# A change to a kernel

A Trainium2 kernel in raw Bass. Each change is traced through the code before it is run; then its result is given, and at the end why.

## The inputs

From the reference program:

~~~python
D_MODEL = 2048
BATCH = 1
SEQ = 256
DEPTH = 1
CTX_LEN = 256
GRID_W = 64
N_DIR = 2
MIX_WIDTH = D_MODEL
GLA_HEADS = 4
GLA_WIDTH = MIX_WIDTH // 2
GLA_DV = GLA_WIDTH // GLA_HEADS
GLA_DK = GLA_DV // 2
GLA_LR = 16
GLA_NORMALIZER = 16.0
MLSTM_HEADS = 4
MLSTM_WIDTH = MIX_WIDTH - GLA_WIDTH
MLSTM_DV = MLSTM_WIDTH // MLSTM_HEADS
MLSTM_DK = MLSTM_DV // 2
CHUNK = 64
D_FF = 128 * ((8 * D_MODEL // 3 + 127) // 128)
CONV_K = 3
EPS = 1e-6
PROJ_SIZES = (GLA_HEADS * GLA_DK, GLA_HEADS * GLA_DK, GLA_WIDTH, GLA_WIDTH, GLA_LR,
              MLSTM_HEADS * MLSTM_DK, MLSTM_HEADS * MLSTM_DK, MLSTM_WIDTH, MLSTM_WIDTH,
              N_DIR * 2 * MLSTM_HEADS)
PROJ_WIDTH = sum(PROJ_SIZES)
PROJ_SPLITS = tuple(int(s) for s in np.cumsum(PROJ_SIZES)[:-1])
DEPTH_2 = 2
PLE_DIM = 256
POOL_EXPAND = 2
E_POOL = POOL_EXPAND * D_MODEL
POOL_WINDOWS = (2, 4, 8, 16)
N_POOL_GROUPS = len(POOL_WINDOWS)
G_POOL = E_POOL // N_POOL_GROUPS
N_HEADS = D_MODEL // 128
V_DIM = 128
def setup_inputs(seed=0):
    out = dict(first_inputs(seed))
    for name, value in second_inputs(seed + 1).items():
        if name != "x":
            out[name + "_2"] = value
    return out
def setup_inputs(seed=0):
    import zlib
    import numpy as np
    out = dict(_drawn_inputs(seed))
    spreads = {}
    factors = {'mlstm_g_norm': 3.092,
     'conv_b': 8.0,
     'post_norm_2': 2.855,
     'pool_scale_2': 3.519,
     'mla_q_norm_2': 6.518,
     'mla_kv_norm_2': 4.033,
     'ple_norm_2': 23.098}
    for name, (base, spread) in spreads.items():
        noise = np.random.default_rng([zlib.crc32(name.encode()), seed]).standard_normal(out[name].shape)
        drawn = base * np.exp(spread * noise) if base else spread * noise
        out[name] = __import__('jax').numpy.asarray(drawn.astype(out[name].dtype))
    for name, factor in factors.items():
        out[name] = (out[name] * factor).astype(out[name].dtype)
    return out
~~~

## The kernel

This version passes the check below. Parts that the changes do not touch are left out, as marked.

~~~python
from contextlib import ExitStack
import numpy as np
import concourse.bass as bass
from concourse import mybir
F32 = mybir.dt.float32
F32R = mybir.dt.float32r
I32 = mybir.dt.int32
I8 = mybir.dt.int8
ALU = mybir.AluOpType
ACT = mybir.ActivationFunctionType
AX = mybir.AxisListType.X
P = 128
D = 2048
KD = D // P
T = 256
HEADS = 4
DK, DV = 128, 256
FF = 5504
KF = FF // P
EPS = 1e-6
NEG = -1e30
GRID_W = 64
GRID_H = T // GRID_W
WINDOWS = (2, 4, 8, 16)
POOL = 4096
NH = 16
SM_SCALE = (128 + 64) ** -0.5
LEVELS = (128, 64, 32, 16, 8, 4, 2, 1)
BLOCKS = 16
SLOT = BLOCKS * P
RING, PAIR = 4, 2
PHASES = [("mod", 96, 0), ("lr", 1, 1), ("key", 8, 8), ("value", 16, 16), ("query", 8, 8),
          ("gate", 16, 16), ("mix_out", 16, 16), ("up", 2 * KF, 2 * KF), ("down", KF, 0),
          ("pool_in", 64, 64), ("group", 16, 16), ("pool_out", 32, 0), ("proj0", 2, 2),
          ("plegate0", 16, 16), ("mla_in", 26, 26), ("uq", 6, 6), ("uk", 4, 4), ("uv", 4, 4),
          ("mla_out", 16, 16), ("proj1", 2, 2), ("plegate1", 16, 16)]
BASE, COUNT, EVAC = {}, {}, {}
_s = _e = 0
for _n, _c, _v in PHASES:
    BASE[_n], COUNT[_n], EVAC[_n] = _s, _c, _e
    _s, _e = _s + _c, _e + _v
SLOTS = _s
VEC, _w = {}, 0
for _n, _c in [("c2", 2 * KD), ("b_mod", 96), ("g1", 16), ("g2", 16), ("gfin", 16), ("conv_w", 9 * KF),
               ("conv_b", KF), ("lr_b", 8), ("gla_g", 2), ("ml_g", 2), ("pre0", 16), ("pre1", 16),
               ("post0", 16), ("post1", 16), ("pscale", 32), ("ple0", 16), ("ple1", 16),
               ("q_norm", 4), ("kv_norm", 4), ("gate_b", 2), ("eps", 1), ("invf", 1), ("halfpi", 1),
               ("corr", 64)]:
    VEC[_n] = _w
    _w += _c
NVEC = _w
KB = 1024
TWO_PI = (6.28125, 0.00193500518798828125, float(2 * np.pi - 6.28125 - 0.00193500518798828125))
SHARED = {
    "sum": [(n, 1) for n in ("n1", "n2", "nf", "np", "post0", "ple0", "m", "q", "kv", "post1", "ple1")],
    "root": [(n, 1) for n in ("n1", "n2", "nf", "np", "post0", "ple0", "m", "q", "kv", "post1", "ple1")],
    "ssq": [("n1", 2)] + [(n, 1) for n in ("nf", "np", "post0", "ple0", "ple1")],
    "part": [(n, 4) for n in ("nf", "np", "ple0", "ple1")],
    "squares": [("n1", 2), ("nf", 4), ("np", 4), ("post0", 8), ("ple0", 4), ("ple1", 4)],
    "steps": [("n2", 32), ("m", 32), ("q", 8), ("kv", 8), ("post1", 32)],
}
for _k in ("made", "hi", "x"):
    SHARED[_k] = [("x1", 8), ("y", 4), ("n2", 4), ("np", 4), ("ple0", 4), ("m", 4), ("lat", 2), ("ple1", 4)]
def reached(kind, name, n=0):
    names = [a for a, _ in SHARED[kind]]
    return sum(c for _, c in SHARED[kind][:names.index(name)]) + n
class Steps:
    def __init__(self, eng, sem, base=0):
        self.eng, self.sem, self.base, self.n = eng, sem, base, 0
    def start(self):
        self.eng.wait_ge(self.sem, self.base)
    def done(self, ins):
        ins.then_inc(self.sem, 1)
        self.n += 1
    def wait(self):
        if self.n:
            self.eng.wait_ge(self.sem, self.base + self.n)
def turns(eng, n, tail=0):
    q = max((n - tail) // RING, 0)
    if q > 1:
        with eng.Fori(0, q) as i:
            for r in range(RING):
                yield i, r
    else:
        q = 0
    for j in range(RING * q, n):
        yield j // RING, j % RING
def build(nc, A, out):
    with ExitStack() as ctx:
        sems = {}
        def sem(name):
            if name not in sems:
                sems[name] = ctx.enter_context(nc.semaphore(name))
            return sems[name]
        arena0 = (nc.sbuf_base + 63) // 64 * 64
        ctx.enter_context(nc.sbuf_tensor("arena", [P, (nc.sbuf_usable_end - arena0 - 64) // 4], F32))
        def at(name, cols, kb, dt=F32, rows=P):
            return nc.alloc_sbuf_tensor_at(name, [rows, cols], dt, offset=arena0 + int(kb * KB))
        RAW = [at(f"raw{i}", SLOT, 8 * i) for i in range(RING)]
        HI = [at(f"hi{i}", SLOT, 32 + 8 * i, F32R) for i in range(PAIR)]
        LO = [at(f"lo{i}", SLOT, 48 + 8 * i, F32R) for i in range(PAIR)]
        vec = at("vec", NVEC, 64)
        mods = at("mods", 192, 67.5)
        eye = at("eye", P, 68.25)
        ones = at("ones", P, 68.75)
        ssq = at("ssq", T, 69.25)
        rs = at("rs", T, 70.25)
        amod = at("amod", 3 * KD, 71.25)
        ch = at("ch", 2 * KD, 71.5, F32R)
        cl = at("cl", 2 * KD, 71.625, F32R)
        csil = at("csil", 2 * KD, 71.75)
        W0 = 72
        wk = lambda name, cols, kb, dt=F32, rows=P: at(name, cols, W0 + kb, dt, rows)
        xh, xl = wk("xh", 2 * KD * T, 0, F32R), wk("xl", 2 * KD * T, 32, F32R)
        xf = wk("xf", 2 * KD * T, 64)
        sq = [wk("sq0", KD * T, 96), wk("sq1", KD * T, 112)]
        rsx = wk("rsx", 2 * T, 128)
        ssqx = wk("ssqx", 2 * T, 130)
        K = wk("K", 2 * 8 * T, 64)
        V = wk("V", 4 * 2048, 80)
        zlr = wk("zlr", 2 * T, 112)
        Q = wk("Q", 8 * T, 114)
        gates = wk("gates", 16 * T, 16)
        loga = wk("loga", 8 * 2 * T, 122)
        softp = wk("softp", 8 * 2 * T, 32)
        cumx = wk("cumx", 8 * T, 0)
        cumc = wk("cumc", 8 * T, 8)
        dec = [wk("dec0", 4 * T, 32), wk("dec1", 4 * T, 36)]
        qk = [wk("qk0", 4 * T, 40), wk("qk1", 4 * T, 44)]
        w_lr = wk("w_lr", 8 * P, 138, rows=16)
        att = [wk("att0", 8 * P, 48), wk("att1", 8 * P, 52)]
        cross = [wk("cross0", 4 * P, 56), wk("cross1", 4 * P, 58)]
        kend = wk("kend", 4 * T, 60)
        kend_t = wk("kend_t", 2 * 4 * P, 122)
        state = [wk("state0", 4 * DV, 126), wk("state1", 4 * DV, 130)]
        qb = [wk("qb0", 4 * T, 134), wk("qb1", 4 * T, 138)]
        rep_sel = wk("rep_sel", 8 * P, 142, rows=64)
        lvl = wk("lvl", 2 * 7 * P, 146, I8)
        sel_if = wk("sel_if", P, 148, rows=32)
        osq = wk("osq", 8 * T, 32)
        rgrp = wk("rgrp", 4 * T, 40)
        yf = wk("yf", 16 * T, 48)
        neg_g = wk("neg_g", 8 * T, 0)
        em = wk("em", 8 * T, 8)
        maskn = wk("maskn", 4 * T, 32)
        wgt = [wk("wgt0", 4 * T, 36), wk("wgt1", 4 * T, 40)]
        ri = wk("ri", 2 * T, 122, rows=64)
        rf = wk("rf", 2 * T, 124, rows=64)
        rl = wk("rl", 2 * T, 126, rows=64)
        rg = wk("rg", 2 * T, 128, rows=64)
        rm = wk("rm", 2 * T, 130, rows=64)
        gtok = wk("gtok", 4 * 64, 132)
        rden = [wk("rden0", T, 44), wk("rden1", T, 45)]
        tmpo = wk("tmpo", 2 * T, 46)
        omix = wk("omix", 8 * T, 122)
        yh, yl = wk("yh", 16 * T, 64, F32R), wk("yl", 16 * T, 80, F32R)
        R = wk("R", KD * T, 134)
        tmpx = wk("tmpx", T, 118)
        tn = wk("tn", KD * T, 118)
        x2h, x2l = wk("x2h", KD * T, 86, F32R), wk("x2l", KD * T, 102, F32R)
        hh, hl = wk("hh", KF * T, 0, F32R), wk("hl", KF * T, 43, F32R)
        pad = [wk("pad0", 6 * 66, 118), wk("pad1", 6 * 66, 120)]
        acc = [wk("acc0", T, 122), wk("acc1", T, 123)]
        sil = [wk("sil0", T, 124), wk("sil1", T, 125)]
        ht = [wk("ht0", T, 126), wk("ht1", T, 127)]
        UPW = 16 + T
        pnt = wk("pnt", KD * T, 64)
        xph, xpl = wk("xph", KD * T, 96, F32R), wk("xpl", KD * T, 112, F32R)
        ph, pl = wk("ph", 32 * T, 0, F32R), wk("pl", 32 * T, 32, F32R)
        sg = wk("sg", 32 * T, 64)
        y2h, y2l = wk("y2h", 32 * T, 64, F32R), wk("y2l", 32 * T, 96, F32R)
        up = [wk("up0", UPW, 128), wk("up1", UPW, 129.0625)]
        ws = [wk("ws0", UPW, 130.125), wk("ws1", UPW, 131.1875)]
        pf = wk("pf", T, 132.25)
        gt = [wk("gt0", 2 * T, 128), wk("gt1", 2 * T, 130)]
        O = wk("O", KD * T, 0)
        ot = wk("ot", KD * T, 16)
        pj0 = wk("pj0", KD * T, 32)
        pth0, ptl0, ptr0 = wk("pth0", 2 * T, 48, F32R), wk("ptl0", 2 * T, 50, F32R), wk("ptr0", 2 * T, 52)
        gxh, gxl = wk("gxh", KD * T, 64, F32R), wk("gxl", KD * T, 80, F32R)
        sgt = [wk("sgt0", T, 54), wk("sgt1", T, 55)]
        mnt = wk("mnt", KD * T, 0)
        xmh, xml = wk("xmh", KD * T, 96, F32R), wk("xml", KD * T, 112, F32R)
        ql = wk("ql", 8 * T, 16)
        kpr = wk("kpr", 2 * T, 24)
        kp = wk("kp", 2 * T, 26)
        cs = wk("cs", 2 * T, 28)
        sg2 = wk("sg2", 16 * T, 32)
        lath, latl = wk("lath", 8 * T, 48, F32R), wk("latl", 8 * T, 56, F32R)
        ssqk = wk("ssqk", T, 30)
        rsk = wk("rsk", T, 31)
        qn = wk("qn", 16 * T, 64)
        qp = wk("qp", 8 * T, 16)
        rt = [wk(f"rt{i}", T, 128 + i) for i in range(4)]
        qraw = wk("qraw", 4 * T, 0)
        kn = wk("kn", 16 * T, 96)
        v2 = wk("v2", 2 * 2048, 112)
        tmpq = wk("tmpq", T, 30)
        tmpg = wk("tmpg", T, 53)
        s_ = [wk("s0", 384, 0), wk("s1", 384, 1.5)]
        p_ = [wk("p0", 384, 3), wk("p1", 384, 4.5)]
        pt = [wk("pt0", 384, 6), wk("pt1", 384, 7.5)]
        maska = wk("maska", 384, 9)
        yt = [wk("yt0", T, 11), wk("yt1", T, 12)]
        stat = wk("stat", 16 * 8, 13)
        y3h, y3l = wk("y3h", 16 * T, 48, F32R), wk("y3l", 16 * T, 80, F32R)
        pj1 = wk("pj1", KD * T, 16)
        ot1 = wk("ot1", KD * T, 32)
        fxh, fxl = wk("fxh", KD * T, 96, F32R), wk("fxl", KD * T, 112, F32R)
        pth1, ptl1, ptr1 = wk("pth1", 2 * T, 128, F32R), wk("ptl1", 2 * T, 130, F32R), wk("ptr1", 2 * T, 132)
        post = wk("post", T, 86, I32)
        ang = [wk(f"ang{i}", T, 87 + i) for i in range(4)]
        PS = [ctx.enter_context(nc.psum_tensor(f"ps{i}", [P, 512], F32)) for i in range(8)]
        raw_loaded = [sem(f"raw_loaded{i}") for i in range(RING)]
        hi_ready, lo_ready = sem("hi_ready"), sem("lo_ready")
        slot_used = sem("slot_used")
        evacuated = sem("evacuated")
        def v(name, j=0, n=1):
            return vec[:, bass.ds(VEC[name] + j, n)] if not isinstance(j, int) else \
                vec[:, VEC[name] + j:VEC[name] + j + n]
        def blk(t, j, n=1):
            return t[:, bass.ds(j * T, n * T)] if not isinstance(j, int) else t[:, j * T:(j + n) * T]
        def where(phase, i, r):
            return BASE[phase] + RING * i + r
        block = ctx.enter_context(nc.Block())
        @block.sync
        def _(sp):
            def load(s, i, r):
                if not isinstance(s, int) or s >= RING:
                    sp.wait_ge(lo_ready, 2 * s - 2 * RING + 2)
                sp.dma_start(RAW[r][:, :], A["weights"][bass.ds(s, 1)].rearrange("a p n -> (a p) n")
                             if not isinstance(s, int) else A["weights"][s]).then_inc(raw_loaded[r], 16)
            for r in range(RING):
                load(r, 0, r)
            turns_ = SLOTS // RING
            with sp.Fori(1, turns_) as i:
                for r in range(RING):
                    load(i * RING + r, i, r)
            for s in range(turns_ * RING, SLOTS):
                load(s, 0, s % RING)
            sp.wait_ge(sem("gate1_used"), 1 + KD)
            sp.dma_start(out, R[:, :]).then_inc(sem("stored"), 16)
            sp.wait_ge(sem("stored"), 16)
        @block.scalar
        def _(act):
            def split(phase, i, r, ahead=2):
                t = where(phase, i, r) + ahead
                if isinstance(t, int) and t >= SLOTS:
                    return
                p = BASE[phase] + r + ahead
                act.wait_ge(raw_loaded[p % RING], 16 * (i + p // RING + 1))
                if not isinstance(t, int) or t >= 2:
                    act.wait_ge(slot_used, t - 1)
                for h in range(2):
                    c = slice(h * SLOT // 2, (h + 1) * SLOT // 2)
                    act.activation(HI[p % PAIR][:, c], RAW[p % RING][:, c], ACT.Copy).then_inc(hi_ready, 1)
            def round_hi(name, dst, src, quads=4):
                for q in range(quads):
                    act.wait_ge(sem("operand_made"), reached("made", name, q + 1))
                    act.activation(blk(dst, 4 * q, 4), blk(src, 4 * q, 4), ACT.Copy).then_inc(sem("operand_hi"), 1)
            def root(name, dst, src, n):
                act.wait_ge(sem("norm_sum"), reached("sum", name, 1))
                act.activation(dst, src, ACT.Sqrt, bias=v("eps"), scale=1.0 / n).then_inc(sem("norm_root"), 1)
            def square(name, dst, src, quads=4):
                for q in range(quads):
                    act.wait_ge(sem("part_ready"), reached("part", name, q + 1))
                    act.activation(blk(dst, 4 * q, 4), blk(src, 4 * q, 4), ACT.Square).then_inc(sem("squares_ready"), 1)
            act.dma_start(vec[:, :], A["vec"]).then_inc(sem("vec_loaded"), 16)
            act.dma_start(eye[:, :], A["eye"]).then_inc(sem("eye_loaded"), 16)
            act.dma_start(xf[:, :], A["xt"]).then_inc(sem("x_loaded"), 16)
            for dst, name in ((lvl, "lvl"), (rep_sel, "rep_sel"), (sel_if, "sel_if"), (w_lr, "w_lr")):
                act.dma_start(dst[:, :], A[name]).then_inc(sem("tables_loaded"), 16)
            act.wait_ge(sem("vec_loaded"), 16)
            act.activation(csil[:, :], v("c2", 0, 2 * KD), ACT.Silu).then_inc(sem("c_act"), 1)
            act.wait_ge(sem("c_act"), 1)
            act.activation(ch[:, :], csil[:, :], ACT.Copy).then_inc(sem("c_hi"), 1)
            split("mod", 0, -2)
            split("mod", 0, -1)
            act.wait_ge(sem("x_loaded"), 16)
            for s in range(2):
                act.activation(sq[s][:, :], blk(xf, KD * s, KD), ACT.Square).then_inc(sem("squares_ready"), 1)
            root("n1", rsx[:, :], PS[2][:, :], D)
            for i, r in turns(act, 96):
                split("mod", i, r)
            round_hi("x1", xh, xf, 8)
            split("lr", 0, 0)
            act.wait_ge(slot_used, BASE["lr"] + 1)
            act.activation(zlr[:, :], PS[0][:, :], ACT.Copy).then_inc(evacuated, 1)
            kview = K[:, :].rearrange("p (s b t) -> p s b t", s=2, b=8)
            for half, scale in ((0, 1.0), (1, DK ** -0.5)):
                for r in range(4):
                    b = 4 * half + r
                    split("key", half, r)
                    act.wait_ge(slot_used, BASE["key"] + b + 1)
                    act.activation(kview[:, :, b, :], PS[b % 2][:, :].rearrange("p (s t) -> p s t", s=2),
                                   ACT.Copy, scale=scale).then_inc(evacuated, 1)
            with act.Fori(0, 2) as i:
                for r in range(8):
                    split("value", 2 * i, r)
                    if r % 4 == 3:
                        act.wait_ge(slot_used, BASE["value"] + 8 * i + r + 1)
                        for tt in range(4):
                            act.activation(V[:, bass.ds(i * 1024 + (tt * 2048 + (r // 4) * 512), 512)],
                                           PS[4 * (r // 4) + tt][:, :], ACT.Copy).then_inc(evacuated, 1)
            for half, scale in ((0, DK ** -0.5), (1, 1.0)):
                for r in range(4):
                    b = 4 * half + r
                    split("query", half, r)
                    act.wait_ge(slot_used, BASE["query"] + b + 1)
                    act.activation(blk(Q, b), PS[b % 2][:, 0:T], ACT.Copy, scale=scale).then_inc(evacuated, 1)
            for half, func in ((0, ACT.Silu), (1, ACT.Sigmoid)):
                with act.Fori(2 * half, 2 * half + 2) as i:
                    for r in range(4):
                        split("gate", i, r)
                        act.wait_ge(slot_used, where("gate", i, r) + 1)
                        act.activation(blk(gates, 4 * i + r), PS[r % 2][:, 0:T], func).then_inc(evacuated, 1)
            act.wait_ge(sem("dec_abs"), 1)
            act.activation(softp[:, :], softp[:, :], ACT.Exp, scale=-1.0).then_inc(sem("dec_exp"), 1)
            act.wait_ge(sem("dec_exp"), 1)
            act.activation(softp[:, :], softp[:, :], ACT.Ln, bias=1.0).then_inc(sem("dec_ln"), 1)
            for d in range(2):
                act.wait_ge(sem("kend_arg"), d + 1)
                act.activation(dec[0][:, :], dec[0][:, :], ACT.Exp, scale=1 / 16.0).then_inc(sem("kend_exp"), 1)
                if d:
                    act.wait_ge(sem("qb_ready"), d)
                act.activation(dec[1][:, :], blk(cumx, 4 * d, 4), ACT.Exp, scale=1 / 16.0).then_inc(sem("qb_exp"), 1)
                for t in range(2):
                    act.wait_ge(sem("kend_turned"), 2 * d + t + 1)
                    act.activation(kend_t[:, t * 512:(t + 1) * 512], PS[t][:, :], ACT.Copy).then_inc(sem("kend_t_ready"), 1)
                for g in range(2):
                    act.wait_ge(sem("state_done"), 2 * d + g + 1)
                    act.activation(state[d][:, g * 512:(g + 1) * 512], PS[2 + g][:, :], ACT.Copy).then_inc(sem("state_ready"), 1)
            NL = len(LEVELS)
            for n in range(2 * NL):
                act.wait_ge(sem("lvl_arg"), n + 1)
                act.activation(dec[n % 2][:, :], dec[n % 2][:, :], ACT.Exp, scale=1 / 16.0).then_inc(sem("lvl_exp"), 1)
                if n % NL == 0:
                    act.wait_ge(sem("lvl_scores"), n + 1)
                    act.activation(cross[n // NL][:, :], PS[4][:, :], ACT.Copy).then_inc(sem("cross_ready"), 1)
            for h in range(HEADS):
                act.wait_ge(sem("gla_out"), h + 1)
                act.activation(blk(osq, 2 * h, 2), PS[h][:, :], ACT.Square).then_inc(sem("gla_sq"), 1)
            for g in range(2):
                act.wait_ge(sem("gla_sum"), g + 1)
                act.activation(rgrp[:, g * 512:(g + 1) * 512], PS[4 + g][:, :], ACT.Sqrt, bias=v("eps"),
                               scale=1.0 / DV).then_inc(sem("gla_root"), 1)
            act.wait_ge(sem("operand_made"), reached("made", "y", 2))
            act.dma_start(maskn[:, :], A["maskn"]).then_inc(sem("maskn_loaded"), 16)
            act.wait_ge(sem("f_abs"), 1)
            act.activation(rl[:, :], rl[:, :], ACT.Exp, scale=-1.0).then_inc(sem("f_exp"), 1)
            act.wait_ge(sem("f_exp"), 1)
            act.activation(rl[:, :], rl[:, :], ACT.Ln, bias=1.0).then_inc(sem("f_ln"), 1)
            act.wait_ge(sem("m_rows"), 1)
            act.activation(rm[:, 0:T], rm[:, 0:T], ACT.Exp, scale=-1.0).then_inc(sem("em_rows"), 1)
            for n in range(4):
                act.wait_ge(sem("neg_g_rep"), n + 1)
                act.activation(neg_g[:, n * 512:(n + 1) * 512], PS[n][:, :], ACT.Copy).then_inc(sem("neg_g_ready"), 1)
            for n in range(4):
                act.wait_ge(sem("em_rep"), n + 1)
                act.activation(em[:, n * 512:(n + 1) * 512], PS[4 + n][:, :], ACT.Copy).then_inc(sem("em_ready"), 1)
            act.wait_ge(sem("g_turned"), 1)
            act.activation(gtok[:, :], PS[0][:, 0:256], ACT.Copy).then_inc(sem("gtok_ready"), 1)
            act.wait_ge(sem("gtok_ready"), 1)
            act.dma_start(R[:, :], A["xt"][:, 0:KD * T]).then_inc(sem("R_loaded"), 16)
            for n in range(9):
                h, d = n // 2, n % 2
                if n < 8:
                    W = wgt[n % 2]
                    if n >= 2:
                        act.wait_ge(sem("ml_done"), n - 1)
                    for t in range(2, 4):
                        c = t * 64 + 32 * d + h
                        act.activation(W[:, t * T:(t + 1) * T], blk(neg_g, 4 * d + h), ACT.Exp,
                                       bias=gtok[:, c:c + 1]).then_inc(sem("w_ctx"), 1)
                    act.wait_ge(sem("w_arg"), n + 1)
                    act.activation(W[:, 0:2 * T], W[:, 0:2 * T], ACT.Exp).then_inc(sem("w_x"), 1)
                if n >= 2 and d == 0:
                    act.wait_ge(sem("ml_h"), h)
                    act.activation(tmpo[:, :], blk(omix, 2 * h - 2, 2), ACT.Square).then_inc(sem("ml_sq"), 1)
                    act.wait_ge(sem("ml_sum"), h)
                    act.activation(rden[(h - 1) % 2][:, :], PS[7][:, 0:T], ACT.Sqrt, bias=v("eps"),
                                   scale=1.0 / DV).then_inc(sem("ml_root"), 1)
            act.wait_ge(sem("ml_done"), 8)
            round_hi("y", yh, yf)
            for i, r in turns(act, 16):
                split("mix_out", i, r)
            root("n2", rs[:, :], PS[2][:, 0:T], D)
            round_hi("n2", x2h, tn)
            for i, r in turns(act, 2 * KF):
                split("up", i, r)
                j, b = 2 * i + r // 2, (r // 2) % 2
                if r % 2 == 0:
                    act.wait_ge(slot_used, where("up", i, r) + 1)
                    if r == 0:
                        act.wait_ge(sem("pads_zeroed"), 1)
                    act.wait_ge(sem("conv"), 9 * j)
                    act.activation(pad[b][:, :].rearrange("p (y x) -> p y x", x=66)[:, 1:1 + GRID_H, 1:1 + GRID_W],
                                   PS[r % 2][:, 0:T].rearrange("p (y x) -> p y x", x=GRID_W), ACT.Copy).then_inc(evacuated, 1)
                else:
                    act.wait_ge(sem("conv"), 9 * j + 9)
                    act.activation(sil[b][:, :], acc[b][:, :], ACT.Silu, bias=v("conv_b", j)).then_inc(sem("ff_silu"), 1)
# ... lines 402 to 436 left out
            def p_operand(tag, ptr, pth):
                act.dma_start(ptr[:, :], A["pt"][:, tag * 2 * T:(tag + 1) * 2 * T]).then_inc(sem(f"p{tag}_loaded"), 16)
                act.wait_ge(sem(f"p{tag}_loaded"), 16)
                act.activation(pth[:, :], ptr[:, :], ACT.Copy).then_inc(sem(f"p{tag}_hi"), 1)
            def proj(tag, pj):
                for s in range(2):
                    split(f"proj{tag}", 0, s)
                    act.wait_ge(slot_used, BASE[f"proj{tag}"] + s + 1)
                    for b in range(4):
                        ins = act.activation(blk(pj, 8 * s + 2 * b, 2), PS[4 + b][:, :], ACT.Copy)
                    ins.then_inc(evacuated, 1)
            def gate(tag, tail=0):
                name = f"plegate{tag}"
                for i, r in turns(act, 16, tail):
                    split(name, i, r)
                    act.wait_ge(slot_used, where(name, i, r) + 1)
                    act.wait_ge(sem(f"gate{tag}_used"), 4 * i + r)
                    act.activation(sgt[r % 2][:, :], PS[r % 2][:, 0:T], ACT.Sigmoid).then_inc(evacuated, 1)
# ... lines 455 to 478 left out
            for s in range(6):
# ... lines 480 to 483 left out
                for b in range(2):
                    dst = blk(qn, 4 * s + 2 * b, 2) if s < 4 else blk(qraw, 2 * b, 2)
                    ins = act.activation(dst, PS[2 * (s % 2) + b][:, :], ACT.Copy)
                ins.then_inc(evacuated, 1)
            for s in range(4):
# ... lines 489 to 531 left out
        def _(dve):
            own = Steps(dve, sem("vector_steps"))
            def split(phase, i, r, ahead=2):
                t = where(phase, i, r) + ahead
                if isinstance(t, int) and t >= SLOTS:
                    return
                p = BASE[phase] + r + ahead
                for h in range(2):
                    c = slice(h * SLOT // 2, (h + 1) * SLOT // 2)
                    dve.wait_ge(hi_ready, 2 * t + h + 1)
                    dve.tensor_tensor(LO[p % PAIR][:, c], RAW[p % RING][:, c], HI[p % PAIR][:, c].bitcast(F32),
                                      ALU.subtract).then_inc(lo_ready, 1)
            def recip(name, dst):
                dve.wait_ge(sem("norm_root"), reached("root", name, 1))
                own.done(dve.reciprocal(dst, dst))
                own.wait()
            def rest(name, q, hi, lo, src):
                dve.wait_ge(sem("operand_hi"), reached("hi", name, q + 1))
                dve.tensor_tensor(blk(lo, 4 * q, 4), blk(src, 4 * q, 4), blk(hi, 4 * q, 4).bitcast(F32),
                                  ALU.subtract).then_inc(sem("operand_rest"), 1)
            def normed(name, src, gain, dst, hi, lo, inv=None, shift=None, quads=4):
                for q in range(quads + 1):
                    if q < quads:
                        for b in range(4 * q, 4 * q + 4):
                            ins = dve.scalar_tensor_tensor(blk(dst, b), blk(src, b), gain(b),
                                                           (inv(b) if inv else rs)[:, :], ALU.mult, ALU.mult)
                            if shift:
                                own.done(ins)
                        if shift:
                            own.wait()
                            for b in range(4 * q, 4 * q + 4):
                                ins = dve.tensor_scalar(blk(dst, b), blk(dst, b), shift(b), None, ALU.add)
                        ins.then_inc(sem("operand_made"), 1)
                    if q:
                        rest(name, q - 1, hi, lo, dst)
            def accumulate(st, src, tmp, total=ssq):
                st.start()
                st.done(dve.tensor_tensor(tmp[:, :], src, src, ALU.mult))
                st.wait()
                st.done(dve.tensor_tensor(total[:, :], total[:, :], tmp[:, :], ALU.add))
            def add_squares(name, src, count=4):
                dve.wait_ge(sem("squares_ready"), reached("squares", name, count))
                dve.tensor_reduce(ssq[:, :], src[:, 0:KD * T].rearrange("p (k t) -> p t k", t=T), AX,
                                  ALU.add).then_inc(sem("ssq_ready"), 1)
            def clear_ssq():
                own.done(dve.memset(ssq[:, :], 0.0))
                own.wait()
# ... lines 579 to 622 left out
            for n in range(8):
                step = 1 if n < 4 else -1
                for s, dst in ((0, cumx), (1, cumc)):
                    src = loga[:, n * 512 + s * T:n * 512 + (s + 1) * T][:, ::step]
                    own.done(dve.tensor_tensor_scan(blk(dst, n)[:, ::step], src, src, 0.0, ALU.add, ALU.bypass))
            own.wait()
            qg, kg = Q[:, 0:4 * T], K[:, 0:4 * T]
# ... lines 630 to 653 left out
            NL = len(LEVELS)
            for n in range(2 * NL + 1):
# ... lines 656 to 658 left out
                    def half(t, w):
                        return t.rearrange("p (b c x) -> p b c x", c=2, x=x)[:, :, w, :]
# ... lines 661 to 666 left out
                if n >= 1 and (n - 1) % NL:
                    m = n - 1
                    d1, l1 = m // NL, m % NL
                    dve.wait_ge(sem("lvl_scores"), m + 1)
                    mask = lvl[:, (7 * d1 + l1 - 1) * P:(7 * d1 + l1) * P][:, None, :].to_broadcast([P, 4, P])
                    for g in range(2):
                        ins = dve.copy_predicated(att[d1][:, g * 512:(g + 1) * 512].rearrange("p (a j) -> p a j", j=P), mask,
# ... lines 674 to 699 left out
            own.wait()
            def scan(dst, src, op):
                for row, st in ((0, 1), (32, -1)):
                    a = src[row:row + 32, T:2 * T][:, ::st]
                    own.done(dve.tensor_tensor_scan(dst[row:row + 32, T:2 * T][:, ::st], a, a, 0.0, op, ALU.bypass))
                own.wait()
                for row, st, last in ((0, 1, 2 * T - 1), (32, -1, T)):
                    a = src[row:row + 32, 0:T][:, ::st]
                    own.done(dve.tensor_tensor_scan(dst[row:row + 32, 0:T][:, ::st], a, a,
                                                    dst[row:row + 32, last:last + 1], op, ALU.bypass))
                own.wait()
            scan(rl, rf, ALU.add)
# ... lines 712 to 719 left out
            for n in range(9):
                if n < 8:
                    h, d = n // 2, n % 2
                    W = wgt[n % 2]
# ... lines 724 to 831 left out
            for g in range(4):
                with dve.Fori(2 * g, 2 * g + 2) as i:
                    for r in range(4):
# ... lines 835 to 840 left out
                        for l in range(g + 1):
                            dst, lag = ws[l % 2], 1 << l
                            st.done(dve.tensor_tensor(dst[:, 16:UPW], src[:, 16:UPW], src[:, 16 - lag:UPW - lag], ALU.add))
                            st.wait()
                            src = dst
                        st.done(dve.tensor_tensor(src[:, 16:32], src[:, 16:32], v("corr", 16 * g, 16), ALU.mult))
                        st.wait()
# ... lines 848 to 874 left out
            def p_rest(tag, ptr, pth, ptl):
                dve.wait_ge(sem(f"p{tag}_hi"), 1)
                dve.tensor_tensor(ptl[:, :], ptr[:, :], pth[:, :].bitcast(F32), ALU.subtract).then_inc(sem(f"p{tag}_x"), 1)
            def after_block(tag, o_t, xh_, xl_):
                recip(f"post{tag}", rs[:, :])
                for q in range(4):
                    for b in range(4 * q, 4 * q + 4):
                        own.done(dve.scalar_tensor_tensor(blk(O, b), blk(O, b), v(f"post{tag}", b), rs[:, :], ALU.mult, ALU.mult))
                    own.wait()
                    dve.tensor_tensor(blk(R, 4 * q, 4), blk(R, 4 * q, 4), blk(O, 4 * q, 4), ALU.add).then_inc(sem("part_ready"), 1)
                add_squares(f"ple{tag}", o_t)
                recip(f"ple{tag}", rs[:, :])
                normed(f"ple{tag}", R, lambda b: v(f"ple{tag}", b), o_t, xh_, xl_)
# ... lines 888 to 926 left out
            def rotate(d1, d2, x1, x2, signal=None):
                cos, sin = cs[:, 0:T], cs[:, T:2 * T]
                own.wait()
                for n, (a, c) in enumerate(((x1, cos), (x2, sin), (x2, cos), (x1, sin))):
                    own.done(dve.tensor_tensor(rt[n][:, :], a, c, ALU.mult))
                own.wait()
                own.done(dve.tensor_tensor(d1, rt[0][:, :], rt[1][:, :], ALU.subtract))
                ins = dve.tensor_tensor(d2, rt[2][:, :], rt[3][:, :], ALU.add)
                ins.then_inc(sem(signal), 1) if signal else own.done(ins)
# ... lines 936 to 1005 left out
        def _(pe):
            def mm3(o, wh, wl, ah, al, start, stop, swap=False):
                kw = dict(skip_group_check=True)
                if swap:
                    pe.matmul(o, ah, wh, start=start, stop=False, **kw)
                    pe.matmul(o, ah, wl, start=False, stop=False, **kw)
                    return pe.matmul(o, al, wh, start=False, stop=stop, **kw)
                pe.matmul(o, wh, ah, start=start, stop=False, **kw)
                pe.matmul(o, wh, al, start=False, stop=False, **kw)
                return pe.matmul(o, wl, ah, start=False, stop=stop, **kw)
            def slot(phase, i, r, product, count=BLOCKS):
                s = where(phase, i, r)
                p = (BASE[phase] + r) % PAIR
                for n in range(count):
                    if n % (count // 2) == 0:
                        pe.wait_ge(lo_ready, 2 * s + n // (count // 2) + 1)
                    c = slice(n * SLOT // count, (n + 1) * SLOT // count)
                    ins = product(n, HI[p][:, c], LO[p][:, c])
                ins.then_inc(slot_used, 1)
            def out_major(phase, i, r, ah, al, bank=None):
                u = 4 * i + r
                if not isinstance(u, int) or EVAC[phase] + u - 1 > 0:
                    pe.wait_ge(evacuated, EVAC[phase] + u - 1)
                slot(phase, i, r, lambda n, h, l: mm3(PS[r % 2][:, 0:T], h, l, blk(ah, n), blk(al, n), n == 0, n == 15))
            def sum_squares(name, kind, o=None, src=None):
                done = dict(SHARED[kind])[name]
                pe.wait_ge(sem({"steps": "square_steps", "ssq": "ssq_ready"}[kind]), reached(kind, name, done))
                src = ssq[:, :] if src is None else src
                o = PS[2][:, 0:T] if o is None else o
                pe.matmul(o, ones[:, :], src, start=True, stop=True, skip_group_check=True).then_inc(sem("norm_sum"), 1)
# ... lines 1036 to 1046 left out
            def both(phase, i, r, bank):
                o = PS[bank][:, :].rearrange("p (s t) -> p s t", s=2)
                slot(phase, i, r, lambda n, h, l: mm3(o, h, l, xhv[:, :, n, :], xlv[:, :, n, :], n == 0, n == 15))
# ... lines 1050 to 1059 left out
                    def product(n, h, l):
                        for tt in range(4):
                            k, s = 4 * q + n, tt // 2
                            c = slice((s * KD + k) * T + (tt % 2) * P, (s * KD + k) * T + (tt % 2 + 1) * P)
                            ins = mm3(PS[4 * g + tt][:, :], h, l, xh[:, c], xl[:, c], k == 0, k == 15, swap=True)
                        return ins
# ... lines 1066 to 1073 left out
            for n in range(8):
                pe.matmul(PS[n][:, :], w_lr[:, n * P:(n + 1) * P], zlr[0:16, :], start=True, stop=True).then_inc(sem("dec_z"), 1)
            pe.wait_ge(sem("dec_abs"), 1)
            for g in range(2):
# ... lines 1078 to 1101 left out
            NL = len(LEVELS)
# ... lines 1103 to 1147 left out
            for n in range(2):
                ins = pe.matmul(PS[5 + n][0:64, :], sel_if[:, n * 64:(n + 1) * 64], zlr[0:32, :], start=True, stop=True)
            ins.then_inc(sem("if_rows"), 1)
            pe.wait_ge(sem("m_rows"), 1)
            for src, ready, done, first in ((ri, "m_rows", "neg_g_rep", 0), (rm, "em_rows", "em_rep", 4)):
                pe.wait_ge(sem(ready), 1)
                for n in range(8):
                    ins = pe.matmul(PS[first + n // 2][:, (n % 2) * T:(n % 2 + 1) * T], rep_sel[:, n * P:(n + 1) * P],
                                    src[:, 0:T], start=True, stop=True, skip_group_check=True)
                    if n % 2:
# ... lines 1158 to 1164 left out
            def ml_scores(h):
                if h >= 2:
                    pe.wait_ge(sem("ml_w"), 2 * h - 2)
                for s in range(2):
                    for t in range(2):
                        c = (8 * s + 4 + h) * T + t * P
                        ins = pe.matmul(PS[2 * (h % 2) + s][:, t * T:(t + 1) * T], K[:, c:c + P], blk(Q, 4 + h),
                                        start=True, stop=True, skip_group_check=True)
                ins.then_inc(sem("ml_scores"), 1)
            ml_scores(0)
            for n in range(9):
                h, d = n // 2, n % 2
                if n < 8:
                    if d == 0 and h + 1 < HEADS:
                        ml_scores(h + 1)
                    W = wgt[n % 2]
# ... lines 1181 to 1208 left out
            def k_major(phase, ah, al):
                def one(i, r, u, first=False):
                    return slot(phase, i, r, lambda n, h, l: mm3(
                        PS[n // 2][:, (n % 2) * T:(n % 2 + 1) * T], h, l, blk(ah, u), blk(al, u), first and n % 2 == 0, False))
                for r in range(4):
                    one(0, r, r, first=r == 0)
                n = COUNT[phase] // 4
                with pe.Fori(1, n) as i:
                    for r in range(4):
                        one(i, r, 4 * i + r)
                for u in range(4 * n, COUNT[phase]):
                    one(n, u % 4, u)
# ... lines 1221 to 1235 left out
            def proj(tag, pth, ptl):
                pe.wait_ge(sem(f"p{tag}_x"), 1)
                for s in range(2):
                    if s:
                        pe.wait_ge(evacuated, EVAC[f"proj{tag}"] + 1)
                    slot(f"proj{tag}", 0, s, lambda n, h, l: mm3(
                        PS[4 + n // 4][:, (n // 2 % 2) * T:(n // 2 % 2 + 1) * T], h, l, blk(pth, n % 2), blk(ptl, n % 2),
                        n % 2 == 0, n % 2 == 1))
# ... lines 1244 to 1260 left out
                for s in range(n_slots):
                    e = EVAC[name] + (s - 1)
                    pe.wait_ge(evacuated, e)
                    slot(name, s // 4, s % 4, lambda n, h, l: mm3(
                        PS[2 * (s % 2) + n // 8][:, (n // 4 % 2) * T:(n // 4 % 2 + 1) * T], h, l,
                        blk(lath, first + n % 4), blk(latl, first + n % 4), n % 4 == 0, n % 4 == 3))
            for s in range(4):
                pe.wait_ge(evacuated, EVAC["uv"] + s - 1)
                def product(n, h, l):
                    for t in range(2):
                        c = slice((4 + n) * T + t * P, (4 + n) * T + (t + 1) * P)
                        ins = mm3(PS[2 * (s % 2) + t][:, :], h, l, lath[:, c], latl[:, c], n == 0, n == 3, swap=True)
                    return ins
                slot("uv", 0, s, product, count=4)
            pe.wait_ge(evacuated, EVAC["mla_out"])
            pe.wait_ge(sem("q_rot"), 2)
            for n in range(NH + 2):
                if n < NH:
                    m, row = n // 4, 32 * (n % 4)
                    if n >= 2:
                        pe.wait_ge(sem("s_masked"), n - 1)
                    for t in range(2):
                        o = PS[n % 2][:, P * t:P * t + P * (t + 1)]
                        pe.matmul(o, qn[:, n * T + t * P:n * T + (t + 1) * P], kn[:, n * T:n * T + (t + 1) * P],
                                  start=True, stop=False, skip_group_check=True)
                        for a in range(2):
                            ins = pe.matmul(o, qp[row:row + 32, (4 * a + m) * T + t * P:(4 * a + m) * T + (t + 1) * P],
                                            kp[row:row + 32, a * T:a * T + (t + 1) * P], start=False, stop=a == 1,
                                            skip_group_check=True)
                    ins.then_inc(sem("scores_done"), 1)
                if 1 <= n <= NH:
                    h = n - 1
                    pe.wait_ge(sem("p_norm"), h + 1)
                    if h >= 2:
                        pe.wait_ge(sem("pt_ready"), h - 1)
                    for t in range(3):
                        ins = pe.transpose(PS[4 + h % 2][:, t * P:(t + 1) * P], p_[h % 2][:, t * P:(t + 1) * P], eye[:, :])
                    ins.then_inc(sem("p_turned"), 1)
                if n >= 2:
                    h = n - 2
                    pe.wait_ge(sem("pt_ready"), h + 1)
                    if h >= 2:
                        pe.wait_ge(sem("o_made"), h - 1)
                    va, vb, w = v2[:, h * P:(h + 1) * P], v2[:, 2048 + h * P:2048 + (h + 1) * P], pt[h % 2]
                    o = PS[2 + h % 2]
                    pe.matmul(o[:, 0:P], va, w[:, 0:P], start=True, stop=True, skip_group_check=True)
                    pe.matmul(o[:, P:T], va, w[:, P:2 * P], start=True, stop=False, skip_group_check=True)
                    pe.matmul(o[:, P:T], vb, w[:, 2 * P:3 * P], start=False, stop=True,
                              skip_group_check=True).then_inc(sem("pv_done"), 1)
            pe.wait_ge(sem("y3_x"), 16)
            for i, r in turns(pe, 16):
                out_major("mla_out", i, r, y3h, y3l)
            proj(1, pth1, ptl1)
            sum_squares("post1", "steps")
            sum_squares("ple1", "ssq")
            pe.wait_ge(sem("operand_rest"), reached("x", "ple1", 4))
            for i, r in turns(pe, 16, tail=4):
                out_major("plegate1", i, r, fxh, fxl)
def blocks(w, outs=None):
    k, n = w.shape
    return w.reshape(k // P, P, n // P, P).transpose(2, 1, 0, 3)
def slots(w):
    b = blocks(w)
    n, _, kb, _ = b.shape
    per = BLOCKS // kb
    return b.reshape(n // per, per, P, kb, P).transpose(0, 2, 1, 3, 4).reshape(n // per, P, SLOT)
def k_slots(w):
    return w.reshape(-1, P, SLOT)
def wide_slots(w):
    k, n = w.shape
    return w.reshape(k // 512, 4, P, n // 512, 512).transpose(3, 0, 2, 1, 4).reshape(-1, P, SLOT)
def rows(a):
    return a.reshape(-1, P).T
def tokens(a):
    t, f = a.shape
    return a.reshape(t, f // P, P).transpose(2, 1, 0).reshape(P, -1)
def lay_out(x):
    A = {}
    w_in = x["w_in"][0]
    gq, gk, gv, gg, glr, mq, mk, mv, mo, mg = np.split(w_in, np.cumsum(
        [512, 512, 1024, 1024, 16, 512, 512, 1024, 1024]), axis=1)
    up_w = x["w_up"][0]
    gate_up = blocks(up_w).reshape(2, KF, P, SLOT).transpose(1, 0, 2, 3).reshape(2 * KF, P, SLOT)
    mi = x["mla_w_in_2"][0]
    k1, k2 = mi[:, 1024:1056], mi[:, 1056:1088]
    uq = x["mla_w_uq_2"][0].reshape(512, NH, 192)
    pe1 = uq[:, :, 128:160].reshape(512, 4, 1, P)
    pe2 = uq[:, :, 160:192].reshape(512, 4, 1, P)
    ukv = x["mla_w_ukv_2"][0].reshape(512, NH, 256)
    grp = x["pool_w_group_2"][0]
    parts = [slots(x["w_mod"][0]),
             slots(np.concatenate([glr, mg, np.zeros((D, P - 32), np.float32)], 1)),
             slots(gk), slots(mk), wide_slots(np.concatenate([gv, mv], 1)), slots(gq), slots(mq), slots(gg), slots(mo),
             slots(x["w_out"][0]), gate_up, k_slots(x["w_down"][0]), slots(x["pool_w_in_2"][0])]
    parts += [slots(g) for g in grp]
    parts += [k_slots(x["pool_w_out_2"][0]), slots(x["ple_w_proj_2"][0]), slots(x["ple_w_gate_2"][0]),
              slots(np.concatenate([mi[:, :1024]] + [k1] * 4 + [k2] * 4 + [mi[:, 1088:]], 1)),
              slots(uq[:, :, :128].reshape(512, 2048)),
              slots(np.concatenate([pe1, pe2], 2).reshape(512, 1024)),
              slots(ukv[:, :, :128].reshape(512, 2048)), wide_slots(ukv[:, :, 128:].reshape(512, 2048)),
              slots(x["mla_w_out_2"][0]), slots(x["ple_w_proj_2"][1]), slots(x["ple_w_gate_2"][1])]
    A["weights"] = np.concatenate(parts)
    assert A["weights"].shape[0] == SLOTS
    c2 = np.stack([rows(x["c"][0]), rows(x["c_ctx"])], 2).reshape(P, 2 * KD)
    gate_b = np.zeros((P, 2), np.float32)
    for d in range(2):
        gate_b[32 * d:32 * d + HEADS] = x["mlstm_b_gate"][0, d].T
    one = np.ones((P, 1), np.float32)
    invf = (np.float32(10000.0) ** (-np.arange(0, 64, 2, dtype=np.float32) / np.float32(64))).astype(np.float32)
    corr = np.concatenate([w / np.minimum(np.arange(16) + 1, w) for w in WINDOWS]).astype(np.float32)
    cols = {"c2": c2, "b_mod": rows(x["b_mod"][0]), "g1": rows(x["g_norm1"][0]), "g2": rows(x["g_norm2"][0]),
            "gfin": rows(x["g_final"]), "conv_w": x["conv_w"][0].reshape(9, KF, P).transpose(2, 1, 0).reshape(P, -1),
            "conv_b": rows(x["conv_b"][0]), "lr_b": rows(x["gla_b_lr"][0].reshape(-1)), "gla_g": rows(x["gla_g_norm"][0]),
            "ml_g": rows(x["mlstm_g_norm"][0]), "pre0": rows(x["pre_norm_2"][0]), "pre1": rows(x["pre_norm_2"][1]),
            "post0": rows(x["post_norm_2"][0]), "post1": rows(x["post_norm_2"][1]), "pscale": rows(x["pool_scale_2"][0]),
            "ple0": rows(x["ple_norm_2"][0]), "ple1": rows(x["ple_norm_2"][1]), "q_norm": rows(x["mla_q_norm_2"][0]),
            "kv_norm": rows(x["mla_kv_norm_2"][0]), "gate_b": gate_b, "eps": one * np.float32(EPS),
            "invf": np.tile(invf, 4)[:, None], "halfpi": one * np.float32(np.pi / 2), "corr": one * corr[None]}
    A["vec"] = np.concatenate([cols[n] for n in VEC], 1).astype(np.float32, copy=False)
    A["eye"] = np.eye(P, dtype=np.float32)
    A["xt"] = np.concatenate([tokens(x["x"][0]), tokens(x["ctx"][0])], 1)
    A["pt"] = np.concatenate([tokens(x["p_2"][0, 0]), tokens(x["p_2"][1, 0])], 1)
    A["pos"] = np.broadcast_to(x["positions_2"].astype(np.int32, copy=False), (P, T))
    A["w_lr"] = x["gla_w_lr"][0].transpose(1, 0, 2).reshape(16, 8 * P)
    i, j = np.arange(P)[:, None], np.arange(P)[None, :]
    lv = []
    for d in range(2):
        for h in LEVELS[1:]:
            m = (i // (2 * h) == j // (2 * h)) & (i // h % 2 == 0) & (j // h % 2 == 1)
            lv.append(m if d == 0 else m.T)
    A["lvl"] = np.concatenate(lv, 1).astype(np.int8)
    rep = np.zeros((64, 8, P), np.float32)
    for n in range(8):
        rep[32 * (n // 4) + n % 4, n] = 1.0
    A["rep_sel"] = rep.reshape(64, -1)
    sel = np.zeros((32, 2, 64), np.float32)
    for f in range(2):
        for d in range(2):
            for h in range(HEADS):
                sel[16 + 8 * d + 4 * f + h, f, 32 * d + h] = 1.0
    A["sel_if"] = sel.reshape(32, -1)
    jj = np.arange(T)[None, :]
    mn = [np.where((t * P + i <= jj) if d == 0 else (t * P + i >= jj), 0.0, NEG) for d in range(2) for t in range(2)]
    A["maskn"] = np.concatenate(mn, 1).astype(np.float32)
    causal = np.where(j <= i, 0.0, NEG)
    A["maska"] = np.concatenate([causal, np.zeros((P, P)), causal], 1).astype(np.float32)
    return {k: np.ascontiguousarray(a) for k, a in A.items()}
def kernel(**inputs):
    import concourse.bacc as _bacc
    from concourse.bass_utils import run_bass_kernel_spmd as _run
    x = {k: np.asarray(a) for k, a in inputs.items()}
    arrays = lay_out(x)
    nc = _bacc.Bacc("TRN2", target_bir_lowering=False, num_devices=1, dynamic_dma_scratch_size=1024)
    aps = {k: nc.dram_tensor(f"in_{k}", a.shape, mybir.dt.from_np(a.dtype), kind="ExternalInput").ap()
           for k, a in arrays.items()}
    out = nc.dram_tensor("out_0", (P, KD * T), F32, kind="ExternalOutput").ap()
    build(nc, aps, out)
    r = _run(nc, [{f"in_{k}": a for k, a in arrays.items()}], core_ids=[0])
    got = r.results[0]["out_0"]
    return np.ascontiguousarray(got.reshape(P, KD, T).transpose(2, 1, 0).reshape(1, T, D))
~~~

## The check

Each version is built for the chip and then run in the instruction-level simulator with its race detector on. The run must end, and the outputs must be finite and agree with the reference within bounds. A version can fail by a data race, a semaphore race, a deadlock, NaN or inf, wrong values, a read of memory that it has not written, or a refusal by the build. The simulator fills memory that was never written with NaN and refuses most reads of bytes that still belong to an earlier tile.

## Change 1, to the kernel above

~~~diff
--- before.py
+++ after.py
@@ -136,6 +136,7 @@
         qb = [wk("qb0", 4 * T, 134), wk("qb1", 4 * T, 138)]
         rep_sel = wk("rep_sel", 8 * P, 142, rows=64)
         lvl = wk("lvl", 2 * 7 * P, 146, I8)
+        lvl_words = wk("lvl_words", 2 * 7 * P // 4, 146, I32)
         sel_if = wk("sel_if", P, 148, rows=32)
         osq = wk("osq", 8 * T, 32)
         rgrp = wk("rgrp", 4 * T, 40)
@@ -268,7 +269,7 @@
             act.dma_start(vec[:, :], A["vec"]).then_inc(sem("vec_loaded"), 16)
             act.dma_start(eye[:, :], A["eye"]).then_inc(sem("eye_loaded"), 16)
             act.dma_start(xf[:, :], A["xt"]).then_inc(sem("x_loaded"), 16)
-            for dst, name in ((lvl, "lvl"), (rep_sel, "rep_sel"), (sel_if, "sel_if"), (w_lr, "w_lr")):
+            for dst, name in ((lvl_words, "lvl"), (rep_sel, "rep_sel"), (sel_if, "sel_if"), (w_lr, "w_lr")):
                 act.dma_start(dst[:, :], A[name]).then_inc(sem("tables_loaded"), 16)
             act.wait_ge(sem("vec_loaded"), 16)
             act.activation(csil[:, :], v("c2", 0, 2 * KD), ACT.Silu).then_inc(sem("c_act"), 1)
@@ -1388,7 +1389,7 @@
         for h in LEVELS[1:]:
             m = (i // (2 * h) == j // (2 * h)) & (i // h % 2 == 0) & (j // h % 2 == 1)
             lv.append(m if d == 0 else m.T)
-    A["lvl"] = np.concatenate(lv, 1).astype(np.int8)
+    A["lvl"] = np.concatenate(lv, 1).astype(np.int8).view(np.int32)
     rep = np.zeros((64, 8, P), np.float32)
     for n in range(8):
         rep[32 * (n // 4) + n % 4, n] = 1.0
~~~

### Trace

1. Hunks in order.
   - Hunk 1 adds `lvl_words = wk("lvl_words", 2 * 7 * P // 4, 146, I32)`, a second SBUF name at the offset of `lvl`.
   - Hunk 2 makes the ACT-queue load write `lvl_words` instead of `lvl`, still with `.then_inc(sem("tables_loaded"), 16)`.
   - Hunk 3 appends `.view(np.int32)` to the host array, changing the shape and dtype of `in_lvl` in DRAM.

2. Bytes of the new name. `lvl` has 2·7·128 = 1792 int8 columns, so 1792 bytes per partition. `lvl_words` has 1792 // 4 = 448 int32 columns, and 448·4 = 1792 bytes. Both start at `arena0 + (72 + 146)·1024`, so they cover exactly the same bytes: work offset 146 KiB to 147.75 KiB. `rep_sel` occupies 142 to 146 KiB, and `sel_if` starts at 148 KiB. No neighbour is entered, and the space total does not grow, because the name is placed inside the existing arena.

3. Alignment. `arena0 = (nc.sbuf_base + 63) // 64 * 64` is a multiple of 64 and 218·1024 is a multiple of 4. The Trainium skill's SBUF page asks that an operand start at a multiple of its element size; an int32 start here satisfies that. The int8 view may start anywhere.

4. Does the host view succeed? `.view(np.int32)` needs a contiguous last axis whose byte length divides by 4. The seven masks of d = 0 are row-ordered `m`, while those of d = 1 are `m.T`, column-ordered. Could the concatenation come out column-ordered, so that the view raises or groups bytes down partitions? Here `m` comes from broadcasting a column `i` with a row `j`, which gives row order. With inputs of conflicting order numpy's concatenate keeps row order, and `astype` preserves that. Each row is then 1792 consecutive bytes, and the view gives (128, 448). The closing lines are `np.concatenate(lv, 1)` with its first seven inputs row-ordered, and the divisible length.

5. DRAM and DMA types. `mybir.dt.from_np(a.dtype)` turns int32 into the type already used for `A["pos"]`. The DMA now goes from int32 [128, 448] to int32 [128, 448]: equal shapes and equal dtypes. This matters because a cast during DMA is allowed only from GpSimd, as the Trainium skill's DMA page states, and this one is issued by `act`. Source and destination changed together, so no cast arises. The slowest dimension stays 128, so the transfer still spreads over 16 engines, with one 1792-byte run per partition.

6. Do the predicate bytes keep their order? On the host, word w of a row holds int8 columns 4w to 4w+3 in memory order. The DMA copies words unchanged. Word 0 lands on bytes 0 to 3 and word 447 on bytes 1788 to 1791. The reader is
   `mask = lvl[:, (7 * d1 + l1 - 1) * P:(7 * d1 + l1) * P]`.
   For d1 = 0, l1 = 1 it reads columns 0 to 127, which are words 0 to 31. For d1 = 1, l1 = 1 it reads 896 to 1023, words 224 to 255. The last, d1 = 1, l1 = 7, reads 1664 to 1791, words 416 to 447. Every byte is the byte that the int8 load placed there. The element type that `copy_predicated` sees is still I8, because `lvl` remains its operand.

7. Who writes `lvl` before its first read? Nothing writes under that name now; the bytes arrive through `lvl_words`. Is this an unwritten or foreign read? The allocations are fixed-address names at one offset, and access is by address; this is not a slot passing from one tile to another. All 1792 bytes per partition over 128 partitions are written, so no initial NaN fill remains in the read range.

8. Ordering. The loop still issues four DMAs, each adding 16 to `tables_loaded`, for a total of 64; the loop order is unchanged. The DVE wait before the first use of the tables is in left-out lines, which the diff does not touch. The reads sit after `dve.wait_ge(sem("lvl_scores"), m + 1)`. No increment, wait or issuing queue moved, so the shared completion count is the one that existed before.

9. Other writers of the region. The printed buffers nearest it are `R` at 134 KiB with 16·256·4 = 16 KiB, ending at 150 KiB, which does overlap the mask bytes. Its load waits for `gtok_ready`, in the mLSTM part after the level masks. The new name adds no later access, so that reuse is as before.

10. Weighing. The host view could have failed on layout, the DMA on a dtype mismatch, and the reader on byte order; each is closed. The riskiest new access is the DVE reading `lvl` bytes that were delivered as `lvl_words`, closed by the shared offset 146 and the equal 1792-byte extent. The forecast is a pass.

Verdict before the run: it passes the check (chance of passing: 95 in 100).

### Result

The version read memory that it had not written, or went out of bounds.

~~~text
RuntimeError: Attempt to read data for sbuf tensor lvl_99 (id: 57) accessed memory that's potentially conflicting with
  - lvl_words_100 (line 98, 
~~~

## Trying a fix

The message says that a read of tensor `lvl_99` (id 57) touches memory that may conflict with `lvl_words_100`; it is cut after "line 98, ". Both names come from `wk` at offset 146 and cover the same 1792 bytes per partition. The DMA now writes `lvl_words`, while `mask = lvl[:, ...]` feeds `copy_predicated` under the older name. The bytes therefore belong to another allocation when they are read. Hunk 1, which allocates the second tensor, set this off; hunk 2 put it to use. A repair has to give the load a word view of the tensor that is read. Deriving `lvl_words` from `lvl` leaves one owner and covers every reader, including any in left-out lines. No other printed name is added by the change.

~~~diff
--- before.py
+++ after.py
@@ -137,5 +137,5 @@
         rep_sel = wk("rep_sel", 8 * P, 142, rows=64)
         lvl = wk("lvl", 2 * 7 * P, 146, I8)
-        lvl_words = wk("lvl_words", 2 * 7 * P // 4, 146, I32)
+        lvl_words = lvl[:, :].bitcast(I32)
         sel_if = wk("sel_if", P, 148, rows=32)
         osq = wk("osq", 8 * T, 32)
~~~

The write and the read now belong to one tensor, and the int32 view of 1792 int8 columns has 448 columns, equal to the source. Dtypes, waits, counts and space stay as they were. The new risk is the bitcast: the printed ones keep the element size, while this one goes from one byte to four and is sliced again in the loop. The row is contiguous and divides by four, so a pass is likely. Chance of passing: 85 in 100.

The patched version passed the check.

The run confirms that a size-changing `bitcast` of `lvl` builds and that one owner for write and read ends the refusal; the patched version was not run on a chip. The sentence that hunk 1 "set this off" needs correcting: overlapping allocations such as `R` over `lvl` stand in the passing kernel, so the second name alone is not shown to be a fault. Hunk 2 moved the write to it while the read stayed on `lvl`. The patch quiets the check: addresses, bytes and order stay the same, and only the second allocation is given up. "A repair has to give the load a word view" is too strong: the `mask` line could take an int8 view instead.

## Why change 1 failed

The rule is that most reads in this simulator, the mask read among them, must go through the tensor that owns the bytes, here the one through which they were last written, and equal addresses do not make two names one owner. It comes from the stated check, which refuses most reads of bytes that still belong to an earlier tile, and from the message. Before the change the load wrote `lvl` itself, which protected the mask read.

By the code only the checker objects: the address, the 1792 bytes and their order are the same under both names, and the semaphore traffic is as in the passing kernel. No version was run on a chip.

The trace in hindsight. Step 7 went wrong. It asked the right question, who writes `lvl` under that name, and answered "Nothing writes under that name now". It then dismissed the answer with "access is by address; this is not a slot passing from one tile to another", an assumption that nothing printed supports. `at` calls `nc.alloc_sbuf_tensor_at(name, ...)` for each name, so two calls make two tensors, and a write through one does not count as a write of the other.

The printed code also shows the way to reread bytes under another type: `HI[p % PAIR][:, c].bitcast(F32)` is a view of the same tensor, not a second `at` at the same offset. The patched version shows that such a view may also change the element size.

Step 10 ranked this access as the riskiest and closed it by "the shared offset 146", which does not close it: the write and the read of those shared bytes went through different tensors. The counts in steps 2, 6 and 9 hold on recounting, and step 9's overlap with `R` is real but comes later.

To carry over. When a change adds a second allocation at an occupied offset to give the same bytes another dtype, check that the load and every read of the loaded bytes go through one tensor, with the other type as a `bitcast` view; equal addresses do not satisfy this simulator.
